# A change to a kernel

A Trainium2 kernel in raw Bass for eight cores. Each change is traced through the code before it is run; then its result is given, and at the end why.

## The inputs

From the reference program:

~~~python
D_MODEL = 1024
BATCH = 8
SEQ = 2048
DEPTH = 1
DEC_BATCH = 128
DEC_SEQ = 1
PAST_LEN = 16384
PAGE_SIZE = 128
PLE_DIM = 256
MIX_WIDTH = D_MODEL
GLA_HEADS = 4
GLA_WIDTH = MIX_WIDTH // 2
GLA_DV = GLA_WIDTH // GLA_HEADS
GLA_DK = GLA_DV // 2
GLA_RANK = 16
GLA_GATE_NORM = 16.0
GLA_CHUNK = 64
CONV_WIDTH = MIX_WIDTH - GLA_WIDTH
CONV_GROUPS = 8
CONV_K = 3
D_FF = ((8 * D_MODEL // 3 + 127) // 128) * 128
EPS = 1e-6
N_NORMS = 8
SPLIT_SIZES = (GLA_HEADS * GLA_DK, GLA_HEADS * GLA_DK, GLA_WIDTH, GLA_WIDTH, GLA_RANK, CONV_WIDTH, CONV_WIDTH, CONV_WIDTH)
IN_COLS = sum(SPLIT_SIZES)
kernel_name = "hymba_gla_shortconv_macaron_decoder_step"
def setup_inputs(seed: int = 0) -> dict:
    key = jax.random.key(seed)
    ks = jax.random.split(key, 24)
    nrm = lambda k, shape, scale: jax.random.normal(k, shape, jnp.float32) * scale
    D = D_MODEL
    return {
        "x_prompt": nrm(ks[0], (BATCH, SEQ, D), 1.0),
        "x_sample": nrm(ks[1], (DEC_BATCH, DEC_SEQ, D), 1.0),
        "state_gla": nrm(ks[2], (DEPTH, DEC_BATCH, GLA_HEADS, GLA_DK, GLA_DV), 1.0),
        "state_conv": nrm(ks[3], (DEPTH, DEC_BATCH, CONV_K - 1, CONV_WIDTH), 1.0),
        "p_prompt": nrm(ks[4], (DEPTH, BATCH, SEQ, PLE_DIM), 1.0),
        "p_sample": nrm(ks[5], (DEPTH, DEC_BATCH, DEC_SEQ, PLE_DIM), 1.0),
        "norm_g": 1.0 + nrm(ks[6], (DEPTH, N_NORMS, D), 0.05),
        "w_in": nrm(ks[7], (DEPTH, D, IN_COLS), D ** -0.5),
        "w_gate_up": nrm(ks[8], (DEPTH, GLA_RANK, GLA_HEADS * GLA_DK), GLA_RANK ** -0.5),
        "b_gate": nrm(ks[9], (DEPTH, GLA_HEADS * GLA_DK), 0.1),
        "gla_norm_g": 1.0 + nrm(ks[10], (DEPTH, GLA_DV), 0.05),
        "conv_w": nrm(ks[11], (DEPTH, CONV_K, CONV_WIDTH), CONV_K ** -0.5),
        "w_out": nrm(ks[12], (DEPTH, MIX_WIDTH, D), MIX_WIDTH ** -0.5),
        "ffn1_gate": nrm(ks[13], (DEPTH, D, D_FF), D ** -0.5),
        "ffn1_up": nrm(ks[14], (DEPTH, D, D_FF), D ** -0.5),
        "ffn1_down": nrm(ks[15], (DEPTH, D_FF, D), D_FF ** -0.5),
        "ffn2_gate": nrm(ks[16], (DEPTH, D, D_FF), D ** -0.5),
        "ffn2_up": nrm(ks[17], (DEPTH, D, D_FF), D ** -0.5),
        "ffn2_down": nrm(ks[18], (DEPTH, D_FF, D), D_FF ** -0.5),
        "w_ple_proj": nrm(ks[19], (DEPTH, PLE_DIM, D), PLE_DIM ** -0.5),
        "w_ple_gate": nrm(ks[20], (DEPTH, D, D), D ** -0.5),
    }
~~~

## The kernel

This version passes the check below. Parts that the changes do not touch are left out, as marked.

~~~python
import contextlib
import numpy as np
import concourse.bass as bass
import concourse.mybir as mybir
from concourse.bass_utils import run_bass_kernel_spmd
F32 = mybir.dt.float32
F32R = mybir.dt.float32r
AF = mybir.ActivationFunctionType
ALU = mybir.AluOpType
NCORES = 8
D = 1024
SEQ = 2048
NS = 16
# ... lines 14 to 16 left out
EPS = 1e-6
NTOK = SEQ + NS
TILES = [344] * 6
# ... lines 20 to 26 stand in the diff
C_W = 392
C_OD, C_OV, C_UN, C_LN, C_NI = 0, 128, 256, 384, 512
CR_W = 640
class Ref:
    __slots__ = ("base", "lo", "hi", "ap")
    def __init__(self, base, lo, hi, ap):
        self.base, self.lo, self.hi, self.ap = base, lo, hi, ap
class Buf:
    def __init__(self, name, t, P, W):
        self.name, self.t, self.P, self.W = name, t, P, W
    def v(self, lo, hi, p0=0, p1=None, r=False, a=None, sl=None):
        p1 = self.P if p1 is None else p1
        ap = self.t[p0:p1, lo:hi]
        if r:
            ap = ap.bitcast(F32R)
        if a is not None:
            ap = ap.rearrange("p (a b) -> p a b", a=a)
# ... lines 44 to 49 stand in the diff
        self.streams = {e: [] for e in ("pe", "act", "dve", "pool", "sp")}
        self.seq = {e: 0 for e in COMPUTE}
        self.esem = {e: stack.enter_context(nc.semaphore("s_" + e)) for e in COMPUTE}
        self.dsem, self.dcount = {}, {}
        self.known = {e: {} for e in self.streams}
        self.recs = {}
        self.out_tokens = []
        self.psum_names = set()
        self.done = {}
# ... lines 59 to 64 stand in the diff
    def psum(self, name):
        t = self.stack.enter_context(self.nc.psum_tensor("ps_" + name, [128, 512], F32))
        self.psum_names.add(name)
        return Buf(name, t, 128, 512)
    def _deps_read(self, r, deps, eng):
        ps = r.base in self.psum_names
        for rec in self.recs.get(r.base, []):
# ... lines 72 to 105 left out
    def _reg_write(self, w, tok):
        lst = [rec for rec in self._split(w.base, w.lo, w.hi) if not (w.lo <= rec[0] and rec[1] <= w.hi)]
        lst.append([w.lo, w.hi, tok, {}])
        self.recs[w.base] = lst
    def ready(self, eng, reads, writes):
        deps = set()
        for r in reads:
            self._deps_read(r, deps, eng)
# ... lines 114 to 120 stand in the diff
        for w in writes:
            self._deps_write(w, deps)
        if dma is None:
            self.seq[eng] += 1
            tok = ("e", eng, self.seq[eng])
        else:
            if dma not in self.dsem:
                self.dsem[dma] = self.stack.enter_context(self.nc.semaphore("d_" + dma))
# ... lines 129 to 133 left out
        if dma is None:
            if dur is None:
                dur = 0.19 + 0.00094 * min(width, 1376)
# ... lines 137 to 149 left out
        for d in deps:
            key = (d[0], d[1])
# ... lines 152 to 156 left out
        for key, val in need.items():
# ... lines 158 to 166 left out
    def finish_waits(self, eng="sp"):
# ... lines 168 to 172 left out
    def emit(self, block):
        prog = self
        def sem(key):
            return prog.esem[key[1]] if key[0] == "e" else prog.dsem[key[1]]
        def run(engname, e):
            for waits, fn, tok, ndma in prog.streams[engname]:
                for key, val in waits:
                    e.wait_ge(sem(key), val)
# ... lines 181 to 206 left out
class Tile:
    def __init__(self, idx, t0, n, ns):
        self.idx, self.t0, self.n, self.ns = idx, t0, n, ns
        self.npr = n - ns
        self.chunks = []
        lo = 0
        while lo < self.npr:
            hi = min(self.npr, lo + 128)
            self.chunks.append((lo, hi))
            lo = hi
        o = {}
        o["om"] = 0
        o["E"] = 8 * n
        o["kt"] = 10 * n
        o["qtz"] = 12 * n
        o["vt"] = 16 * n
        o["Einv"] = 16 * n
        o["sp"] = 18 * n
        o["kz"] = 16 * n + max(512 * len(self.chunks), 2 * n + 256 * len(self.chunks))
        o["p"] = 8 * n
        self.o = o
        self.words = max(NJ * n, o["kz"] + 512)
class Stream:
    def __init__(self, name, h, xn, W, rs, rq, sq, sb):
# ... lines 231 to 238 stand in the diff
        self.uc = None
        self.rel = 0
        self.nsq = 0
# ... lines 242 to 247 stand in the diff
        return nc.dram_tensor(name, list(shape), F32, kind="ExternalInput").ap()
    def dout(name, shape):
        return nc.dram_tensor(name, list(shape), F32, kind="ExternalOutput").ap()
# ... lines 251 to 253 left out
    sc_d = din("sc", (128, 4 * 2 * NS))
# ... lines 255 to 282 left out
    NMAX = max(TILES)
    WMAX = max(t.words for t in tiles)
    with contextlib.ExitStack() as stack:
        P = Prog(nc, stack)
        cst = P.sbuf("cst", 128, C_W)
        csr = P.sbuf("csr", 128, CR_W)
# ... lines 289 to 298 left out
        tbs = [P.sbuf(f"tb{i}", 128, 512) for i in range(2)]
        ucxs = [P.sbuf(f"ucx{i}", 128, NMAX + 2) for i in range(2)]
# ... lines 301 to 303 left out
        banks = [P.psum(f"bank{i}") for i in range(8)]
        streams = []
# ... lines 306 to 315 left out
        WR = P.sbuf("wring", 128, RW)
        block = stack.enter_context(nc.Block())
        rot = {"bank": 0, "ta": 0, "tb": 0, "am": 0, "oq": 0, "uc": 0}
        def ring(key, items):
            t = items[rot[key] % len(items)]
            rot[key] += 1
            return t
        held = set()
# ... lines 324 to 330 stand in the diff
                held.add(b.name)
            return b
        def hold():
            while 6 - len(held) < 2:
                yield None
            return nb(True)
        def drop(b):
            held.discard(b.name)
        def ta():
            return ring("ta", tas)
        def tb():
            return ring("tb", tbs)
        def dma_in(eng, name, dst, src):
            P.op(eng, lambda e: e.dma_start(out=dst.ap, in_=src), writes=[dst], dma=name)
        def dma_out(name, dst_ap, src):
            P.op("sp", lambda e: e.dma_start(out=dst_ap, in_=src.ap), reads=[src], dma=name, is_output=True)
        def mms(groups, cover, extra=()):
            def fn(e):
                for out, pairs, first, last in groups:
                    n_ = len(pairs)
                    for i, (a, b) in enumerate(pairs):
                        ins = e.matmul(out.ap, a.ap, b.ap, start=(first and i == 0), stop=(last and i == n_ - 1))
                return ins
            rd = list(extra)
# ... lines 355 to 360 left out
        def mm(out, pairs, first=True, last=True):
            mms([(out, pairs, first, last)], out)
        def transposes(items, cover):
            def fn(e):
                for out, in_, idn in items:
                    ins = e.transpose(out.ap, in_.ap, idn.ap)
                return ins
            rd = []
# ... lines 369 to 371 left out
        def act(out, in_, func, bias=None, scale=None):
            kw, rd = {}, [in_]
            for k, v in (("bias", bias), ("scale", scale)):
                if v is not None:
                    kw[k] = v.ap if isinstance(v, Ref) else v
                    if isinstance(v, Ref):
                        rd.append(v)
            table = "silu" if func in (AF.Silu, AF.Tanh) else "ln" if func in (AF.Ln, AF.Exp) else None
            P.op("act", lambda e: e.activation(out=out.ap, in_=in_.ap, func=func, **kw), reads=rd, writes=[out], table=table)
        def tt(out, in0, in1, op, eng="dve"):
            P.op(eng, lambda e: e.tensor_tensor(out=out.ap, in0=in0.ap, in1=in1.ap, op=op), reads=[in0, in1], writes=[out])
        def stt(out, in0, scalar, in1, op0, op1):
            sc = scalar.ap if isinstance(scalar, Ref) else scalar
            rd = [in0, in1] + ([scalar] if isinstance(scalar, Ref) else [])
# ... lines 386 to 393 stand in the diff
            else:
                P.op(eng, lambda e: e.tensor_copy(out=out.ap, in_=in_.ap), reads=[in_], writes=[out])
        def memset(ref, val=0.0, eng="dve"):
            P.op(eng, lambda e: e.memset(ref.ap, val), writes=[ref])
        ident = lambda k=128: cst.v(C_ID, C_ID + k, 0, k)
        eps1 = cst.v(C_EPS, C_EPS + 1)
        eps4 = cst.v(C_EPS + 1, C_EPS + 2)
        lneps = cst.v(C_EPS + 2, C_EPS + 3)
        gvec = lambda g, c, half=False: (nglh if half else ngl).v(g * 8 + c, g * 8 + c + 1)
# ... lines 403 to 433 left out
        def pump(limit=None):
            freed = min(s.rel for s in streams)
            while wst["issued"] < len(order):
# ... lines 437 to 449 left out
                dst = WR.v(lo, lo + words, r=True)
                src = d[blk * 128:(blk + 1) * 128, w0:w1]
                P.op("pool", (lambda o, s: lambda e: e.dma_start(out=o.ap, in_=s))(dst, src), reads=gate0 if i == 2 else (), writes=[dst],
                     dma=f"ws{i % NWS}")
        def get(S, d, blk, w0=0):
            i = S.wi
            assert order[i][0] is d and order[i][1] == blk and order[i][2] == w0, (i, blk)
            while True:
                pump()
                if i < wst["issued"]:
                    break
                yield None
            S.wi += 1
            base, top = place[i]
            w = lambda lo, hi: WR.v(base + lo, base + hi, r=True)
            w.all = WR.v(base, top)
            return w
# ... lines 467 to 489 stand in the diff
            return Ref(ref.base, ref.lo, ref.hi, ref.ap.rearrange("p (a b) -> p a b", a=2))
# ... lines 491 to 499 stand in the diff
        def nsq(S, n, pair=False):
            if pair:
                S.nsq += S.nsq % 2
            k = S.nsq % 4
            S.nsq += 2 if pair else 1
            return S.sq.v(k * n, (k + (2 if pair else 1)) * n, r=True)
        def half_of(q, n, k):
            return Ref(q.base, q.lo + k * n, q.lo + (k + 1) * n, q.ap[:, k * n:(k + 1) * n])
        def stat(S, q, n, first, last):
# ... lines 509 to 516 stand in the diff
                stat(S, q, n, seen[0] == 0, seen[0] == total - 1)
                seen[0] += 1
# ... lines 519 to 559 stand in the diff
            mm(bank.v(0, n), [(w(lo + k * 128, lo + (k + 1) * 128), xv(S, k, n)) for k in range(8)])
# ... lines 561 to 571 stand in the diff
                release(S)
                w = yield from get(S, fA_d[f], j, 0)
                bg_ = yield from hold()
                yield from unit(S, w, n, 0, bg_)
                release(S)
                t = tgate(S, n)
                def gate(bg_=bg_, t=t):
                    tt(t, bg_.v(0, n), S.rs.v(0, n), ALU.mult)
# ... lines 580 to 600 stand in the diff
                       first=(half == 0), last=(half == 1))
                    release(S)
                def out(m=m, bk=bk):
                    flush(S, n, pend, seen, 9, 3)
                    evac(S, T, m, bk, gpost, True, pend)
                    drop(bk)
                    if m == 4:
                        flush(S, n, pend, seen, 9, 3)
                        t = ta().v(0, n)
                        act(t, S.rs.v(0, n), AF.Ln)
# ... lines 611 to 618 stand in the diff
        gk = {"k": 0}
        def conv_unit(S, T, c, k):
            n = T.n
            if k == 0:
                while T.idx > 0 and not conv_done[T.idx - 1][c]:
                    yield None
            d, w0 = ((wca_d, 0), (wca_d, 1024), (wcb_d, 0))[k]
            w = yield from get(S, d, c, w0)
# ... lines 627 to 633 stand in the diff
            elif k == 1:
                tt(u.v(2, 2 + n), b_.v(0, n), u.v(2, 2 + n), ALU.mult)
            else:
                conv_tail(S, T, c, b_)
            drop(b_)
# ... lines 639 to 663 left out
        def gla_norm(bo, w, osq_ref, eng="act"):
# ... lines 665 to 673 left out
        def mixer(S, T):
# ... lines 675 to 679 left out
            for hh in range(2):
                q0 = 64 * (1 - hh)
                memset(Ref(W.name, o["qtz"], o["qtz"] + 4 * n,
                           W.t[q0:q0 + 64, o["qtz"]:o["qtz"] + 4 * n].rearrange("p (a b) -> p a b", a=4)[:, hh:4:2, :]), 0.0)
# ... lines 684 to 690 stand in the diff
            for i in range(4):
                w = yield from get(S, wg_d, i // 2, (i % 2) * 1024)
                bk = yield from hold()
                yield from unit(S, w, n, 0, bk)
                release(S)
                def out(i=i, bk=bk):
                    t = tgate(S, n)
# ... lines 698 to 705 stand in the diff
                       bt.v(0, 512))
            for k, (lo, hi, smp) in enumerate(secs):
                cp(S.rT.v(k, k + 1, 0, hi - lo), bt.v(k * 128, k * 128 + 1, 0, hi - lo))
            drop(bt)
# ... lines 710 to 730 left out
            for pp in range(2):
                bk = nb()
                groups = []
                for k, (lo, hi, smp) in enumerate(secs):
                    c = hi - lo
                    col = C_NI if smp else C_UN
                    groups.append((bk.v(lo, hi), [(sps[k](pp * 128, (pp + 1) * 128, c), csr.v(col, col + c, 0, c, r=True))], True, True))
                mms(groups, bk.v(0, n))
                act(wv_(S, T, "Einv", pp * n, (pp + 1) * n), bk.v(0, n), AF.Exp, scale=-1.0)
                act(wv_(S, T, "E", pp * n, (pp + 1) * n), bk.v(0, n), AF.Exp)
            yield from conv_chunk(S, T, 1)
            tt(two(I2r, n), two(I2, n), both(S.rs.v(0, n), n), ALU.mult)
            for pp in range(2):
                w = yield from get(S, wkq_d, 0, pp * 1024)
# ... lines 745 to 751 stand in the diff
                drop(bk)
            tt(two(I2r, n), two(E2, n), both(S.rs.v(0, n), n), ALU.mult)
            for pp in range(2):
                w = yield from get(S, wkq_d, 1, pp * 1024)
# ... lines 756 to 762 stand in the diff
                        wv_(S, T, "Einv", pp * n, pp * n + npr, p0, p0 + 64, r=False), ALU.mult, ALU.mult)
                    if ns:
                        stt(wv_(S, T, "qtz", hd * n + npr, (hd + 1) * n, p0, p0 + 64), bk.v(npr, n, p0, p0 + 64), 0.125,
                            S.rs.v(npr, n, p0, p0 + 64), ALU.mult, ALU.mult)
                drop(bk)
# ... lines 768 to 784 left out
            def kz_build(lo, hi):
# ... lines 786 to 789 left out
                dst = W.t[0:c, o["kz"]:o["kz"] + 512].bitcast(F32R).rearrange("p (a q d) -> p a q d", a=2, q=4)[:, :, 0:4:3, :]
                src = bt.t[0:c, 0:256].rearrange("p (a q d) -> p a q d", a=2, q=2)
                P.op("act", lambda e: e.activation(out=dst, in_=src, func=AF.Copy), reads=[bt.v(0, 256)],
                     writes=[W.v(o["kz"], o["kz"] + 512)])
            def step_a(s):
# ... lines 795 to 801 left out
                dst = am.t[0:c, 0:512].bitcast(F32R).rearrange("p (a b) -> p a b", a=4)[:, :, 0:c]
                src = ba.t[0:c, 0:512].rearrange("p (a b) -> p a b", a=4)[:, :, 0:c]
# ... lines 804 to 880 left out
            for s in range(nch):
# ... lines 882 to 890 left out
                bo, oq = step_c(s, am)
# ... lines 892 to 911 left out
            pend, seen = [], [0]
            ks = [4, 5, 6, 7, 0, 1, 2, 3]
            for m in range(8):
                w = yield from get(S, wo_d, m // 2, (m % 2) * 1024)
                bk = yield from hold()
                yield pe([W.v(0, 8 * n), w.all], [bk.v(0, n)])
                flush(S, n, pend, seen, 8, 1)
                mm(bk.v(0, n), [(w(k * 128, (k + 1) * 128), wv_(S, T, "om", k * n, (k + 1) * n)) for k in ks])
                release(S)
                def out(m=m, bk=bk):
# ... lines 922 to 929 stand in the diff
            W, o = S.W, T.o
            kz_build(npr, n)
            kept = S.sq.v(0, 512, 0, NS, r=True)
            act(kept, W.v(o["kz"], o["kz"] + 512, 0, NS), AF.Copy)
            bo = S.sb
# ... lines 935 to 940 left out
            def decay(g, pp):
# ... lines 942 to 945 left out
                P.op("dve", lambda e: e.tensor_tensor(out=sg.ap.rearrange("p (a b) -> p a b", a=G), in0=sn.ap.rearrange("p (a b) -> p a b", a=G), in1=ab, op=ALU.mult),
                     reads=[sn, W.v(o["E"], o["E"] + 2 * n)], writes=[sg])
                return sg, sn
            spread(0)
            for g in range(ng):
# ... lines 951 to 953 left out
                new = []
                for pp in range(2):
                    sg, sn = decay(g, pp)
                    bk = yield from hold()
                    base = (g % 2) * 1024
                    prs = []
                    for hh in range(2):
                        hd = 2 * pp + hh
                        rv = S.xn.t[0:NS, base:base + 512 * G].bitcast(F32R).rearrange("p (a b) -> p a b", a=G)[:, :, hd * 128:(hd + 1) * 128]
                        prs.append((S.sq.v(pp * 256 + hh * 128, pp * 256 + (hh + 1) * 128, 0, NS, r=True),
# ... lines 964 to 970 stand in the diff
                yield "unit"
                for pp in range(2):
                    sg, sn = new[pp]
                    yield pe([sn])
                    groups = []
                    for b in range(G):
                        bb = g * G + b
                        q2 = Ref(W.name, o["qtz"], o["qtz"] + 4 * n,
                                 W.t[:, o["qtz"]:o["qtz"] + 4 * n].bitcast(F32R).rearrange("p (a b) -> p a b", a=4)[:, 2 * pp:2 * pp + 2, npr + bb])
                        col = (pp * NS + bb) * 2
                        groups.append((bo.v(col, col + 2), [(WR.v(sg.lo + b * 128, sg.lo + (b + 1) * 128, r=True), q2)], True, True))
                    mms(groups, bo.v(0, 64))
# ... lines 983 to 989 stand in the diff
            t2 = gla_norm(bo, 64, oq)
            for hd in range(4):
                pp, hh = hd // 2, hd % 2
                src = t2.t[:, 0:64].rearrange("p (a b c) -> p a b c", a=2, b=NS)[:, pp, :, hh]
                P.op("dve", (lambda a_, b_, c_: lambda e: e.tensor_tensor(out=a_, in0=b_, in1=c_, op=ALU.mult))(
                    W.t[:, hd * n + npr:(hd + 1) * n].bitcast(F32R), W.t[:, hd * n + npr:(hd + 1) * n], src),
                    reads=[W.v(hd * n + npr, (hd + 1) * n), t2.v(0, 64)], writes=[W.v(hd * n + npr, (hd + 1) * n)])
# ... lines 997 to 1079 stand in the diff
                        w = yield from get(S, wpg_d, m // 2, q * 1024)
                        ws.append(w)
                    wp_ = yield from get(S, wpp_d, m // 2)
                q = m % 2
                bg_ = yield from hold()
# ... lines 1085 to 1090 stand in the diff
                    release(S)
                t = tgate(S, n)
                def gate(bg_=bg_, t=t):
                    tt(t, bg_.v(0, n), S.rs.v(0, n), ALU.mult)
                    act(t, t, AF.Tanh, scale=0.5)
                    drop(bg_)
                def out(m=m, bp_=bp_, t=t):
                    omr = lambda r: S.W.v(m * n, (m + 1) * n, r=r)
                    stt(omr(True), t, 1.0, bp_.v(0, n), ALU.add, ALU.mult)
                    drop(bp_)
                    flush(S, n, pend, seen, 8, 3)
# ... lines 1102 to 1119 stand in the diff
        dma_in("sp", "c_cst", cst.v(0, C_W), cst_d[:, :])
        dma_in("pool", "c_csr", csr.v(0, CR_W, r=True), csr_d[:, :])
        pump(2)
        for c in range(8):
            load_h(streams[1], tiles[1], c)
        gate0 = [streams[1].h.v(0, 8 * tiles[1].n)]
# ... lines 1126 to 1128 left out
        ts(nglh.v(0, 64), ngl.v(0, 64), 0.5, 0.0, ALU.mult, ALU.add)
        progs = [stream_prog(streams[0], tiles[0::2]), stream_prog(streams[1], tiles[1::2])]
        asks = [None, None]
# ... lines 1132 to 1137 stand in the diff
                alive[k] = False
                asks[k] = None
# ... lines 1140 to 1183 stand in the diff
                steps = 1
                dma_in("sp", "c_sm", sm.v(0, 16), sm_d[:, :])
                dma_in("sp", "c_bg", bgb.v(0, 256), bg_d[:, :])
                dma_in("sp", "c_sc", scb.v(0, 4 * 2 * NS), sc_d[:, :])
                dma_in("pool", "c_wgu", wgu.v(0, 256, r=True), wgu_d[:, :])
                dma_in("pool", "c_wr", wrs.v(0, 128, r=True), wr_d[:, :])
        assert all(s.wi == len(order) for s in streams)
        P.finish_waits("sp")
# ... lines 1192 to 1196 left out
def _prep_shared(inp):
# ... lines 1198 to 1200 left out
    csr = np.zeros((128, CR_W), f32)
# ... lines 1202 to 1260 left out
        sc = inp["state_conv"][0, c * NS:(c + 1) * NS]
# ... lines 1262 to 1275 left out
~~~

## The check

Each version is built for the chip and then run in the instruction-level simulator with its race detector on. The run must end, and the outputs must be finite and agree with the reference within bounds. A version can fail by a data race, a semaphore race, a deadlock, NaN or inf, wrong values, a read of memory that it has not written, or a refusal by the build. The simulator fills memory that was never written with NaN and refuses most reads of bytes that still belong to an earlier tile.

## Change 1, to the kernel above

~~~diff
--- before.py
+++ after.py
@@ -20,7 +20,7 @@
 AHEAD = 6.0
 RUN = 20.0
 URGE = 2.0
-DEEP = 2.5
+LOOK = 0.4
 NWS = 20
 COMPUTE = ("pe", "act", "dve", "pool")
 C_ID, C_MK, C_ONE, C_EPS = 0, 128, 256, 384
@@ -44,6 +44,11 @@
             if sl is not None:
                 ap = ap[:, :, sl[0]:sl[1]]
         return Ref(self.name, lo, hi, ap)
+class Op:
+    __slots__ = ("eng", "fn", "reads", "writes", "kw", "before", "after", "prio", "due")
+    def __init__(self, eng, fn, reads, writes, kw, prio):
+        self.eng, self.fn, self.reads, self.writes, self.kw, self.prio = eng, fn, reads, writes, kw, prio
+        self.before, self.after, self.due = set(), [], None
 class Prog:
     def __init__(self, nc, stack):
         self.nc, self.stack = nc, stack
@@ -59,6 +64,8 @@
         self.free = {e: 0.0 for e in self.streams}
         self.link = 0.0
         self.table = None
+        self.pending = []
+        self.prio = 0.0
     def sbuf(self, name, P, W):
         t = self.stack.enter_context(self.nc.sbuf_tensor("sb_" + name, [P, W], F32))
         return Buf(name, t, P, W)
@@ -114,7 +121,52 @@
         for w in writes:
             self._deps_write(w, deps)
         return max([self.done.get(d, 0.0) for d in deps if not (d[0] == "e" and d[1] == eng == "pe")] + [0.0]) + 0.1
-    def op(self, eng, fn, reads=(), writes=(), dma=None, ndma=1, is_output=False, dur=None, table=None):
+    def clash(self, reads, writes, op):
+        for w in writes:
+            for o in op.reads + op.writes:
+                if w.base == o.base and (w.base in self.psum_names or (w.lo < o.hi and o.lo < w.hi)):
+                    return True
+        for r in reads:
+            for o in op.writes:
+                if r.base == o.base and (r.base in self.psum_names or (r.lo < o.hi and o.lo < r.hi)):
+                    return True
+        return False
+    def blocked(self, reads, writes):
+        return any(self.clash(reads, writes, o) for o in self.pending)
+    def op(self, eng, fn, reads=(), writes=(), **kw):
+        reads, writes = list(reads), list(writes)
+        if eng in ("pe", "pool"):
+            self.settle([o for o in self.pending if self.clash(reads, writes, o)])
+            return self.emit_op(eng, fn, reads, writes, **kw)
+        new = Op(eng, fn, reads, writes, kw, self.prio)
+        for o in self.pending:
+            if self.clash(reads, writes, o):
+                new.before.add(o)
+                o.after.append(new)
+        self.pending.append(new)
+    def settle(self, ops):
+        for o in ops:
+            if o in self.pending:
+                self.settle(sorted(o.before, key=self.pending.index))
+                self.emit_pending(o)
+    def emit_pending(self, o):
+        self.pending.remove(o)
+        for a in o.after:
+            a.before.discard(o)
+        self.emit_op(o.eng, o.fn, o.reads, o.writes, **o.kw)
+    def pick(self):
+        best = None
+        for o in self.pending:
+            if o.before:
+                continue
+            if o.due is None:
+                o.due = self.ready(o.eng, o.reads, o.writes)
+            t = max(o.due, self.free[o.eng])
+            key = (t if o.due > self.free[o.eng] + 0.15 else self.free[o.eng], o.due - o.prio)
+            if best is None or key < best[0]:
+                best = (key, t, o)
+        return best
+    def emit_op(self, eng, fn, reads=(), writes=(), dma=None, ndma=1, is_output=False, dur=None, table=None):
         deps = set()
         for r in reads:
             self._deps_read(r, deps, eng)
@@ -231,8 +283,6 @@
         self.name, self.h, self.xn, self.W, self.rs, self.rq, self.sq, self.sb = name, h, xn, W, rs, rq, sq, sb
         self.wi = 0
         self.rT = None
-        self.tasks = []
-        self.lazy = []
         self.tg = None
         self.ntg = 0
         self.pin = None
@@ -242,6 +292,8 @@
         self.work = 0.0
         self.end = 0.0
         self.stage = 0
+        self.far = False
+        self.tail = None
 def build_program():
     nc = bass.Bass("TRN2", target_bir_lowering=False)
     def din(name, shape):
@@ -324,7 +376,8 @@
         cur = [streams[0]]
         last = {}
         def nb(hold=False):
-            b = min((b_ for b_ in banks[2:] if b_.name not in held), key=lambda b_: (P.ready("pe", [], [b_.v(0, 512)]), last.get(b_.name, 0)))
+            b = min((b_ for b_ in banks[2:] if b_.name not in held),
+                    key=lambda b_: (P.blocked([], [b_.v(0, 512)]), P.ready("pe", [], [b_.v(0, 512)]), last.get(b_.name, 0)))
             rot["bank"] += 1
             last[b.name] = rot["bank"]
             if hold:
@@ -386,8 +439,12 @@
             P.op("dve", lambda e: e.scalar_tensor_tensor(out=out.ap, in0=in0.ap, scalar=sc, in1=in1.ap, op0=op0, op1=op1),
                  reads=rd, writes=[out])
         def ts(out, in0, s1, s2, op0, op1):
-            P.op("dve", lambda e: e.tensor_scalar(out=out.ap, in0=in0.ap, scalar1=s1, scalar2=s2, op0=op0, op1=op1),
-                 reads=[in0], writes=[out])
+            rd = [in0] + ([s1] if isinstance(s1, Ref) else [])
+            sc = s1.ap if isinstance(s1, Ref) else s1
+            if op1 is None:
+                P.op("dve", lambda e: e.tensor_scalar(out=out.ap, in0=in0.ap, scalar1=sc, scalar2=None, op0=op0), reads=rd, writes=[out])
+            else:
+                P.op("dve", lambda e: e.tensor_scalar(out=out.ap, in0=in0.ap, scalar1=sc, scalar2=s2, op0=op0, op1=op1), reads=rd, writes=[out])
         def cp(out, in_, eng="dve"):
             if eng == "act":
                 act(out, in_, AF.Copy)
@@ -467,23 +524,26 @@
         def release(S):
             S.rel = S.wi if S.pin is None else min(S.wi, S.pin)
             pump()
-        def later(S, eng, reads, fn, urge=0.0):
-            S.tasks.append((eng, reads, fn, urge))
-        def run_task(S):
-            eng, reads, fn, urge = S.tasks.pop(0)
+        def later(fn, prio=0.0):
+            keep, P.prio = P.prio, P.prio + prio
             fn()
-        def run_lazy(S):
-            eng, reads, fn, urge = S.lazy.pop(0)
-            fn()
-        def drain(S):
-            while S.tasks:
-                run_task(S)
+            P.prio = keep
         def xall(S, n):
-            return S.xn.v(0, 8 * n)
+            return S.W.v(10 * n, 18 * n) if S.far else S.xn.v(0, 8 * n)
         def hv(S, c, n):
             return S.h.v(c * n, (c + 1) * n)
         def xv(S, c, n, r=True):
-            return S.xn.v(c * n, (c + 1) * n, r=r)
+            return S.W.v((10 + c) * n, (11 + c) * n, r=r) if S.far else S.xn.v(c * n, (c + 1) * n, r=r)
+        def raw(S, c, n, w=1, r=True):
+            return S.W.v((10 + c) * n, (10 + c + w) * n, r=r) if S.far else S.xn.v(c * n, (c + w) * n, r=r)
+        def hid_slot(S, j, n):
+            if S.far:
+                if j < 8:
+                    return S.xn.v(j * n, (j + 1) * n, r=True)
+                k = 18 + j - 8 if j < 12 else 8 + j - 12 if j < 14 else j - 14
+            else:
+                k = j
+            return S.W.v(k * n, (k + 1) * n, r=True)
         def wv_(S, T, name, lo, hi, p0=0, p1=128, r=True, **kw):
             return S.W.v(T.o[name] + lo, T.o[name] + hi, p0, p1, r=r, **kw)
         def two(ref, n):
@@ -491,9 +551,7 @@
         def both(ref, n):
             return Ref(ref.base, ref.lo, ref.hi, ref.ap.unsqueeze(1).to_broadcast([128, 2, n]))
         def pe(reads, writes=(), hot=False):
-            return ("pe", reads, writes, hot)
-        def other(eng, reads, writes=(), urge=0.0):
-            return (eng, reads, writes, urge)
+            return (list(reads), list(writes), hot)
         def tgate(S, n):
             S.ntg += 1
             return S.tg[S.ntg % 2].v(0, n)
@@ -509,8 +567,10 @@
             mm(S.sb.v(0, n), [(csr.v(C_OD, C_OD + 128, r=True), q)], first, last)
         def rsq(S, n, dst, eps):
             t = ta().v(0, n)
+            P.prio = URGE
             act(t, S.sb.v(0, n), AF.Ln, bias=eps)
             act(dst.v(0, n), t, AF.Exp, scale=-0.5)
+            P.prio = 0.0
         def flush(S, n, pend, seen, total, keep=0):
             while len(pend) > keep:
                 q = pend.pop(0)
@@ -519,41 +579,39 @@
         def boundary(S, T, pend, seen, total, gpre, eps):
             n = T.n
             if pend:
-                yield pe(pend, hot=True)
+                yield pe(pend, [S.sb.v(0, n)], True)
                 flush(S, n, pend, seen, total)
             rsq(S, n, S.rq, eps)
             nxt, cnt = [], [0]
-            added = [False] * 8
             def add_pair(c):
-                u = S.xn.v(c * n, (c + 2) * n, r=True)
-                un = S.xn.v(c * n, (c + 2) * n)
+                u = raw(S, c, n, 2)
+                un = raw(S, c, n, 2, r=False)
                 hp = S.h.v(c * n, (c + 2) * n)
                 tt(two(u, n), two(un, n), both(S.rq.v(0, n), n), ALU.mult)
                 tt(hp, hp, un, ALU.add)
-                added[c] = True
             for c in range(0, 8, 2):
-                later(S, "dve", [S.rq.v(0, n), S.xn.v(c * n, (c + 2) * n)], (lambda c_: lambda: add_pair(c_))(c), URGE)
+                P.prio = URGE + 8 - c
+                add_pair(c)
+            S.far = False
             for c in range(0, 8, 2):
-                while not added[c]:
-                    yield None
+                P.prio = URGE + 8 - c
                 hp = S.h.v(c * n, (c + 2) * n)
-                yield other("act", [hp], (), URGE)
                 q = nsq(S, n, True)
                 act(q, hp, AF.Square)
                 for k in range(2):
                     act(xv(S, c + k, n), hv(S, c + k, n), AF.Identity, scale=gvec(gpre, c + k))
                 nxt += [half_of(q, n, 0), half_of(q, n, 1)]
                 if c >= 2:
-                    yield pe(nxt[0:2], hot=True)
+                    yield pe(nxt[0:2], [S.sb.v(0, n)], True)
                     flush(S, n, nxt, cnt, 8, 2)
-            yield pe(nxt, hot=True)
+            yield pe(nxt, [S.sb.v(0, S.sb.W)], True)
             flush(S, n, nxt, cnt, 8)
             rsq(S, n, S.rs, eps1)
         def evac(S, T, m, bank, g, half, pend):
             n = T.n
             q = nsq(S, n)
             act(q, bank.v(0, n), AF.Square)
-            act(xv(S, m, n), bank.v(0, n), AF.Identity, scale=gvec(g, m, half))
+            act(raw(S, m, n), bank.v(0, n), AF.Identity, scale=gvec(g, m, half))
             pend.append(q)
         def unit(S, w, n, lo, bank, hold=True):
             yield pe([xall(S, n), w.all], [bank.v(0, n)])
@@ -561,11 +619,16 @@
         def enter_stage(S, n, products):
             S.stage += 1
             S.end = S.work + products * n * 0.456e-3
-        def ffn(S, T, f, gpost, gnext):
+        def ffn(S, T, f, gpost, gnext, fetch=None, early=None):
             n = T.n
-            hid = lambda j: S.W.v(j * n, (j + 1) * n, r=True)
+            hid = lambda j: hid_slot(S, j, n)
             enter_stage(S, n, 16 * NJ + 176)
             for j in range(NJ):
+                if early is not None and j >= 8 and j < 16:
+                    early(S, T, j - 8)
+                if j == 1 and S.tail is not None:
+                    yield from S.tail()
+                    S.tail = None
                 w = yield from get(S, fA_d[f], j, 1024)
                 bu_ = yield from hold()
                 yield from unit(S, w, n, 0, bu_)
@@ -580,21 +643,16 @@
                     act(t, t, AF.Silu)
                     drop(bg_)
                 def gated(j=j, bu_=bu_, t=t):
-                    while S.lazy:
-                        run_lazy(S)
                     tt(hid(j), bu_.v(0, n), t, ALU.mult)
                     drop(bu_)
-                later(S, "dve", [bg_.v(0, n), S.rs.v(0, n)], gate)
-                later(S, "dve", [bu_.v(0, n), t], gated)
+                later(gate)
+                later(gated)
             pend, seen = [], [0]
-            drain(S)
             for m in range(8):
                 bk = yield from hold()
                 for half in range(2):
-                    if half:
-                        drain(S)
                     w = yield from get(S, fB_d[f], 2 * m + half)
-                    yield pe([S.W.v(half * 11 * n, (half + 1) * 11 * n), w.all] + (pend if half else []), [bk.v(0, n)])
+                    yield pe([hid(half * 11 + kk) for kk in range(11)] + [w.all] + (pend if half else []), [bk.v(0, n)])
                     if half:
                         flush(S, n, pend, seen, 9)
                     mm(bk.v(0, n), [(w(kk * 128, (kk + 1) * 128), hid(half * 11 + kk)) for kk in range(11)],
@@ -611,8 +669,9 @@
                         q = nsq(S, n)
                         act(q, t, AF.Exp, scale=-2.0, bias=lneps)
                         pend.append(q)
-                later(S, "act", [bk.v(0, n)], out)
-            drain(S)
+                later(out)
+            if fetch is not None:
+                fetch()
             yield from boundary(S, T, pend, seen, 9, gnext, 0.0)
         gla_done = [False] * len(tiles)
         conv_done = [[False] * 4 for _ in tiles]
@@ -627,7 +686,6 @@
             b_ = yield from hold()
             yield from unit(S, w, n, 0, b_)
             release(S)
-            yield other("dve", [b_.v(0, n)])
             u = S.uc
             if k == 0:
                 tt(u.v(2, 2 + n), b_.v(0, n), S.rq.v(0, n), ALU.mult)
@@ -684,7 +742,6 @@
             bk = yield from hold()
             yield pe([xall(S, n)], [bk.v(0, n)])
             mm(bk.v(0, n, 0, 16), [(wrs.v(c * 16, (c + 1) * 16, r=True), xv(S, c, n)) for c in range(8)])
-            yield other("dve", [bk.v(0, n), S.rs.v(0, n)])
             tt(W.v(o["kz"], o["kz"] + n, 0, 16, r=True), bk.v(0, n, 0, 16), S.rs.v(0, n, 0, 16), ALU.mult)
             drop(bk)
             tt(S.rq.v(0, n), S.rs.v(0, n), S.rs.v(0, n), ALU.mult)
@@ -698,8 +755,7 @@
                     tt(t, bk.v(0, n), S.rs.v(0, n), ALU.mult)
                     act(wv_(S, T, "om", i * n, (i + 1) * n), t, AF.Silu)
                     drop(bk)
-                later(S, "dve", [bk.v(0, n), S.rs.v(0, n)], out)
-            drain(S)
+                later(out)
             bt = yield from hold()
             yield pe([S.rs.v(0, n), W.v(o["kz"], o["kz"] + n)], [bt.v(0, 512)])
             transposes([(bt.v(k * 128, (k + 1) * 128, 0, hi - lo), S.rs.v(lo, hi), ident()) for k, (lo, hi, smp) in enumerate(secs)],
@@ -745,7 +801,6 @@
                 bk = yield from hold()
                 yield from unit(S, w, n, 0, bk)
                 release(S)
-                yield other("dve", [bk.v(0, n)])
                 tt(wv_(S, T, "kt", pp * n, pp * n + npr), bk.v(0, npr), wv_(S, T, "Einv", pp * n, pp * n + npr, r=False), ALU.mult)
                 if ns:
                     tt(wv_(S, T, "kt", pp * n + npr, (pp + 1) * n), bk.v(npr, n), S.rs.v(npr, n), ALU.mult)
@@ -756,7 +811,6 @@
                 bk = yield from hold()
                 yield from unit(S, w, n, 0, bk)
                 release(S)
-                yield other("dve", [bk.v(0, n)])
                 for hh in range(2):
                     hd, p0 = 2 * pp + hh, hh * 64
                     stt(wv_(S, T, "qtz", hd * n, hd * n + npr, p0, p0 + 64), bk.v(0, npr, p0, p0 + 64), 0.125,
@@ -922,8 +976,7 @@
                     flush(S, n, pend, seen, 8, 3)
                     evac(S, T, m, bk, 3, False, pend)
                     drop(bk)
-                later(S, "act", [bk.v(0, n)], out)
-            drain(S)
+                later(out)
             yield from boundary(S, T, pend, seen, 8, 4, eps1)
         def sample_gla(S, T, sgs, kz_build):
             n, npr = T.n, T.npr
@@ -964,7 +1017,6 @@
                                     Ref(S.xn.name, base, base + 512 * G, rv)))
                     yield pe([S.xn.v(base, base + 512 * G)], [bk.v(0, 256)])
                     mm(bk.v(0, 256), prs)
-                    yield other("dve", [bk.v(0, 256)])
                     tt(sg, sn, bk.v(0, 256), ALU.add)
                     drop(bk)
                     new.append((sg, sn))
@@ -983,7 +1035,6 @@
                     dma_out("o_glas%d_%d" % (pp, g), glas_d[pp, :, g * 256:(g + 1) * 256], sn)
             S.pin = None
             oq = S.xn.v(0, 64, r=True)
-            yield other("act", [bo.v(0, 64)], [oq])
             act(oq, bo.v(0, 64), AF.Square)
             yield "unit"
             yield pe([oq])
@@ -997,83 +1048,59 @@
         def load_p(S, T):
             for k2 in range(2):
                 dma_in("pool", "pin%d%s" % (k2, S.name), wv_(S, T, "p", k2 * T.n, (k2 + 1) * T.n), p_d[k2 * 128:(k2 + 1) * 128, T.t0:T.t0 + T.n])
-        stage_x = tbs + ucxs
         def x_src(T, c):
             return x_d[c * 128:(c + 1) * 128, T.t0:T.t0 + T.n]
         def load_h(S, T, c):
             dma_in("sp", "hin%d%s" % (c, S.name), hv(S, c, T.n), x_src(T, c))
-        def load_s(T, c):
-            t = stage_x[c % 4]
-            dma_in("sp", "xs_" + t.name, t.v(0, T.n), x_src(T, c))
-        def enter_chunk(S, T, c, nxt):
-            n = T.n
-            xr = stage_x[c % 4].v(0, n)
-            act(xv(S, c, n), xr, AF.Identity, scale=gvec(0, c))
-            q = nsq(S, n)
-            act(q, xr, AF.Square)
-            nxt.append(q)
-            if c + 4 < 8:
-                load_s(T, c + 4)
-        owner = [None]
+        def load_x(S, T):
+            for c in range(8):
+                dst = S.W.v((10 + c) * T.n, (11 + c) * T.n, r=True)
+                src = x_src(T, c).bitcast(F32R)
+                dma_in("sp", "xin%d%s" % (c, S.name), dst, src)
         def enter(S, T):
             n = T.n
             nxt, cnt = [], [0]
             for c in range(8):
-                yield other("act", [hv(S, c, n)])
                 act(xv(S, c, n), hv(S, c, n), AF.Identity, scale=gvec(0, c))
                 q = nsq(S, n)
-                act(q, hv(S, c, n), AF.Square)
+                tt(q, hv(S, c, n), hv(S, c, n), ALU.mult)
                 nxt.append(q)
                 if c >= 1:
-                    yield pe([nxt[0]], hot=True)
+                    yield pe([nxt[0]], [S.sb.v(0, S.sb.W)], True)
                     flush(S, T.n, nxt, cnt, 8, 1)
-            yield pe(nxt, hot=True)
+            yield pe(nxt, [S.sb.v(0, S.sb.W)], True)
             flush(S, T.n, nxt, cnt, 8)
             rsq(S, T.n, S.rs, eps1)
-        def turn(S, T, pend, seen, N):
+        def turn(S, T, pend, seen):
             n = T.n
-            nxt, cnt = [], [0]
-            yield pe(pend, hot=True)
+            yield pe(pend, [S.sb.v(0, n)], True)
             flush(S, n, pend, seen, 8)
             rsq(S, n, S.rq, eps4)
-            if N is not None and owner[0] is not S:
-                while owner[0] is not None:
-                    yield None
-                owner[0] = S
-                for c in range(4):
-                    load_s(N, c)
             for c in range(8):
-                if N is not None:
-                    yield other("act", [stage_x[c % 4].v(0, n)], [xv(S, c, n)])
-                    enter_chunk(S, N, c, nxt)
-                    if c >= 1:
-                        yield pe([nxt[0]], hot=True)
-                        flush(S, n, nxt, cnt, 8, 1)
                 def leave(c=c):
                     om = S.W.v(c * n, (c + 1) * n)
                     stt(S.W.v(c * n, (c + 1) * n, r=True), om, gvec(7, c), S.rq.v(0, n), ALU.mult, ALU.mult)
                     tt(hv(S, c, n), hv(S, c, n), om, ALU.add)
                     dma_out("oy%d%s" % (c, S.name), y_d[c * 128:(c + 1) * 128, T.t0:T.t0 + n], hv(S, c, n))
-                    if N is not None:
-                        load_h(S, N, c)
-                S.lazy.append(("dve", [S.rq.v(0, n), S.W.v(c * n, (c + 1) * n)], leave, -URGE))
-            if N is not None:
-                owner[0] = None
-                yield pe(nxt, hot=True)
-                flush(S, n, nxt, cnt, 8)
-                rsq(S, n, S.rs, eps1)
-            else:
-                while S.lazy:
-                    yield None
+                later(leave, -URGE)
         def ple(S, T, N):
             n = T.n
             enter_stage(S, n, 80)
             pend, seen = [], [0]
+            bx, xq, xseen = None, [], [0]
+            if N is not None:
+                bx = yield from hold()
+            def xsum(keep):
+                while len(xq) > keep:
+                    mm(bx.v(0, n), [(csr.v(C_OD, C_OD + 128, r=True), xq.pop(0))], xseen[0] == 0, xseen[0] == 7)
+                    xseen[0] += 1
+            def xprep(c):
+                xr = S.W.v((10 + c) * n, (11 + c) * n)
+                q = S.W.v((18 + c % 4) * n, (19 + c % 4) * n, r=True)
+                act(q, xr, AF.Square)
+                ts(S.W.v((10 + c) * n, (11 + c) * n, r=True), xr, gvec(0, c), None, ALU.mult, None)
+                xq.append(q)
             for m in range(8):
-                if N is not None and owner[0] is None:
-                    owner[0] = S
-                    for c in range(4):
-                        load_s(N, c)
                 if m % 2 == 0:
                     ws = []
                     for q in range(2):
@@ -1085,6 +1112,9 @@
                 bp_ = yield from hold()
                 yield from unit(S, ws[q], n, 0, bg_)
                 flush(S, n, pend, seen, 8, 2)
+                if N is not None:
+                    xsum(2)
+                    xprep(m)
                 yield pe([wp_.all, wv_(S, T, "p", 0, 2 * n)], [bp_.v(0, n)])
                 mm(bp_.v(0, n), [(wp_((q * 2 + k) * 128, (q * 2 + k + 1) * 128), wv_(S, T, "p", k * n, (k + 1) * n)) for k in range(2)])
                 if q == 1:
@@ -1102,18 +1132,33 @@
                     sqr = nsq(S, n)
                     act(sqr, omr(False), AF.Square)
                     pend.append(sqr)
-                later(S, "dve", [bg_.v(0, n), S.rs.v(0, n)], gate)
-                later(S, "dve", [bp_.v(0, n), t], out)
-            drain(S)
-            yield from turn(S, T, pend, seen, N)
+                later(gate)
+                later(out)
+            if N is None:
+                yield from turn(S, T, pend, seen)
+                return
+            yield pe(xq, [bx.v(0, n)], True)
+            xsum(0)
+            P.prio = URGE
+            t = ta().v(0, n)
+            act(t, bx.v(0, n), AF.Ln, bias=eps1)
+            act(S.rs.v(0, n), t, AF.Exp, scale=-0.5)
+            P.prio = 0.0
+            drop(bx)
+            S.far = True
+            S.tail = lambda: turn(S, T, pend, seen)
         def stream_prog(S, mine):
             yield from enter(S, mine[0])
             for k, T in enumerate(mine):
-                yield from ffn(S, T, 0, 1, 2)
+                yield from ffn(S, T, 0, 1, 2, None, load_h if k else None)
                 yield from mixer(S, T)
-                yield from ffn(S, T, 1, 5, 6)
-                load_p(S, T)
-                yield from ple(S, T, mine[k + 1] if k + 1 < len(mine) else None)
+                N = mine[k + 1] if k + 1 < len(mine) else None
+                def fetch(T=T, N=N):
+                    load_p(S, T)
+                    if N is not None:
+                        load_x(S, N)
+                yield from ffn(S, T, 1, 5, 6, fetch)
+                yield from ple(S, T, N)
         dma_in("sp", "c_ngl", ngl.v(0, 64), ngl_d[:, :])
         for c in range(8):
             load_h(streams[0], tiles[0], c)
@@ -1132,6 +1177,7 @@
         alive = [True, True]
         def step(k):
             cur[0] = streams[k]
+            P.prio = 0.0
             try:
                 asks[k] = next(progs[k])
             except StopIteration:
@@ -1140,44 +1186,40 @@
                 streams[k].rel = len(order)
                 pump()
         steps = 0
-        while any(alive):
+        while any(alive) or P.pending:
             for k in range(2):
                 if alive[k] and asks[k] is None:
                     step(k)
             now = P.free["pe"]
+            soon = P.pick()
+            if soon is not None and soon[1] <= now + LOOK:
+                P.emit_pending(soon[2])
+                continue
             best = None
             for k in range(2):
-                S = streams[k]
-                for queue, code in ((S.tasks, 2), (S.lazy, 4)):
-                    if queue:
-                        eng, rd, fn, urge = queue[0]
-                        r = max(P.ready(eng, rd, []), P.free[eng] - (DEEP if urge > 0 else 0.3))
-                        rank = (0, 0, r - urge) if r <= now + 0.2 else (1, r - urge, k)
-                        if best is None or rank < best[0]:
-                            best = (rank, k + code)
-                if not alive[k] or asks[k] is None or len(S.tasks) > 4:
+                if not alive[k] or asks[k] is None:
                     continue
-                eng, rd, wr, hot = asks[k]
-                r = P.ready(eng, rd, wr)
-                if eng != "pe":
-                    r = max(r, P.free[eng] - (DEEP if hot > 0 else 0.3))
-                if r <= now + (0.2 if eng != "pe" else 0.0):
+                rd, wr, hot = asks[k]
+                if P.blocked(rd, wr):
+                    continue
+                r = P.ready("pe", rd, wr)
+                if r <= now:
                     lead = streams[0].work - streams[1].work
                     if streams[0].stage != streams[1].stage:
                         want = k == 1
                     else:
                         want = (k == 0) == (lead < AHEAD or streams[0].end - streams[0].work < RUN)
-                    rank = (0, 0, r - hot) if eng != "pe" else (0, 1 if hot else 2 if want else 3, r)
+                    rank = (0, 1 if hot else 2 if want else 3, r)
                 else:
                     rank = (1, r, k)
                 if best is None or rank < best[0]:
                     best = (rank, k)
+            if soon is not None and (best is None or (best[0][0] == 1 and soon[1] <= best[0][1])):
+                P.emit_pending(soon[2])
+                continue
             if best is None:
                 steps += 1
                 assert steps < 100000, "both streams wait"
-                continue
-            if best[1] > 1:
-                (run_task if best[1] < 4 else run_lazy)(streams[best[1] % 2])
                 continue
             step(best[1])
             if steps == 0 and streams[0].wi == 1:
~~~

### Trace

1. Hunks in order.
- Constants: `DEEP` goes, `LOOK = 0.4` comes.
- `Op` class and `Prog.pending`, `Prog.prio`: builder-side bookkeeping.
- `clash`, `blocked`, `op`, `settle`, `emit_pending`, `pick`: act, dve and sp ops are queued; pe and pool ops are emitted at once after settling their clashes. The old `op` becomes `emit_op`.
- `Stream`: `tasks`, `lazy` go; `far`, `tail` come.
- `nb`: prefers a bank that no pending op touches.
- `ts`: a Ref scalar and `op1=None`.
- `later`, `xall`, `xv`, `raw`, `hid_slot`: with `far`, normalized x lives in W blocks 10 to 17 and hidden blocks 0 to 7 live in xn.
- `boundary`, `evac`, `ffn`, `conv_unit`, `mixer`, `sample_gla`: `other` yields go, `fetch` and `early` come.
- `load_x`: new sp DMAs into W blocks 10 to 17, semaphores `xin{c}{S}`. `stage_x` and `load_s` go.
- `ple`, `turn`, `stream_prog`: bank `bx`, `xprep`, and the tail moved into the next ffn.
- Main loop: chooses between pending ops and stream steps.

2. Order among queued ops. Could a queued op be emitted before one it depends on? A new op gets `new.before.add(o)` for every pending clash, covering read against write, write against read and write against write. `pick` skips an op while `o.before` is non-empty, and `settle` recurses through `before`. A pe or pool op settles its own clashes first. Then `emit_op` takes semaphore deps from the records in emission order, which respects each clash. PSUM clashes go by whole bank. The cached `o.due` can be stale, but it only ranks. This closes at `if o.before: continue`.

3. End of queue. The loop is `while any(alive) or P.pending`, and `finish_waits("sp")` follows it, so no output DMA is left queued. `dma` and `is_output` travel in `**kw` through `emit_op(..., **o.kw)`. Closures in `act`, `tt`, `stt`, `ts` and `dma_in` capture function arguments, so late execution sees the same values.

4. Block map with n = 344 and NJ = 22 (far = True, the second and later tiles' first ffn). j = 0..7 goes to xn blocks 0..7; j = 8..11 to W 18..21; j = 12, 13 to W 8, 9; j = 14..21 to W 0..7. x occupies W 10..17. The four sets are disjoint and W has at least 22n words. W 18..21 held `xprep` squares, whose readers are the `bx` matmuls, all emitted by `xsum(0)`. W 8, 9 held `p`, read by earlier pe ops. W 0..7 hold the old tile's `om`, read by `leave`. `leave` ops are created in `S.tail()` at j == 1, before j = 14, and the write of `hid(14)` clashes with them. No collision.

5. Does `early` overwrite h too soon? At j = 8, `load_h(S, T, 0)` writes h block 0. `leave(c=0)` was queued at j = 1 with its `tt` and its `dma_out` reading that block; the load clashes with them and is ordered. At j = 15 block 7 follows the same path. `boundary` reads h after j = 21, so each block is written by then. Closed.

6. `boundary` in the far state: `raw` gives W 10 + c for the add, then `S.far = False` and `xv` writes xn. The xn blocks hold hidden blocks 0..7, read by the down matmuls already emitted. The Act write depends on them through the records. Closed.

7. Banks. In `ple` each stream holds `bx`, then `bg_` and `bp_`. `hold` waits while `6 - len(held) < 2`, so at most five are held. With both streams at `bx` and `bg_`, four are held; one takes `bp_` (five), and `later(gate)`, `later(out)` run `fn` at once and drop two. The other then proceeds. No circular wait.

8. Sum in `bx`: `xsum(2)` at m = 3 issues the first matmul with `xseen[0] == 0`, the last comes at `xseen[0] == 7` after `xsum(0)`. At m = 4 the square goes to W 18 again, whose matmul was issued at m = 3. Eight products, one group, in a bank that is held throughout. Closed.

9. `ts` in `xprep`: scalar `gvec(0, c)` is a `[128, 1]` fp32 operand in SBUF, input and output in SBUF, one op. The Trainium skill (VectorE) permits a [P, 1] scalar read per partition. It runs in place at equal addresses after `act(q, xr, ...)` has read the raw x; that write-after-read is a clash. Closed.

10. `load_x`. The lines are `dst = S.W.v((10 + c) * T.n, (11 + c) * T.n, r=True)`, `src = x_src(T, c).bitcast(F32R)` and `dma_in("sp", "xin%d%s" % (c, S.name), dst, src)`. For c = 0 the destination is W[:, 3440:3784] and for c = 7 W[:, 5848:6192], 128 by 344, which matches the source shape. Writers and readers: fetched after the second ffn's down matmuls, read by `xprep`. Addresses are sound. The dtype is the question: is a float32r destination legal from the sp queue?

11. `P.op("sp", ...)` ends in `e.dma_start` on the sync engine, which is HWDGE. The page "DMA: Bandwidth & Descriptors" of the Trainium skill says cast during DMA is for SWDGE from GpSimd only, that a float32r source is read as float32, so that a float32r destination always casts, and that this is enforced at build time. The source bitcast therefore does not make the two sides equal: the source counts as float32, the destination as float32r.

12. Against the other DMAs: `c_csr`, `c_wgu`, `c_wr`, the weight ring (`WR.v(lo, lo + words, r=True)`) and `pin` with `wv_` default `r=True` all go through "pool". The printed sp loads, `c_cst`, `c_ngl`, `c_sm`, `c_bg`, `c_sc`, `load_h` and the removed `load_s`, have plain F32 destinations. `load_x` is the only printed sp DMA with `r=True`. Nothing downgrades the AP: `Buf.v` applies `ap.bitcast(F32R)` and `dma_in` passes `dst.ap` unchanged.

13. Is it reached? `stream_prog` calls `load_x(S, N)` in `fetch` whenever `N is not None`. With six tiles, `tiles[0::2]` gives each stream three, so two calls of eight DMAs per stream. The builder executes `fn` when it emits streams, on every schedule, before any simulation.

14. Remaining: the removed `other` yields only steered ranking; semaphore waits come from `emit_op`. `xin` adds 16 semaphores while the four `xs_` ones go; the total cannot be formed from printed lines.

15. Weighing: scheduling, block map, banks and sums close. The DMA of step 11 is certain and is met at build, before any run. The forecast is a refusal of the sp-queue DMA with float32r destination as a cast outside GpSimd.

Verdict before the run: the build refuses it (chance of passing: 10 in 100).

### Result

The version was refused by the build.

~~~text
ValueError: only gpsimd can initiate dmas that cast (dtypes that differ, or float32r to float32r), but attempted to cast in_=AP(tensor=DRamTensorHandle(name='x', shape=VecI64([1024, 2064]), dtype=dt.float32r, base_partition=0, manual_sbuf_range=None, manual_base_name=None, donated_from=None), offset=688, ap=[[2064, 128], [1, 344]], const_val=None, runtime_checks=(), dep_tracking_offset=None) to out=AP(tensor=SBTensorHandle(name='sb_WA', shape=VecI64([128, 7568]), dtype=dt.float32r, base_partition=0, manual_sbuf_range=None, manual_base_name=None, donated_from=None), offset=3440, ap=[[7568, 128], [1, 344]], const_val=None, runtime_checks=(), dep_tracking_offset=None)
  line 256, in emit: @block.sync
  line 258, in _: run("sp", e)
  line 235, in run: res = fn(e)
  line 397, in <lambda>: P.op(eng, lambda e: e.dma_start(out=dst.ap, in_=src), writes=[dst], dma=name)
~~~

## Trying a fix

Step 11 found this fault: the refused `e.dma_start` under `@block.sync` is `load_x` for c = 0, offset=3440 in `sb_WA`, float32r on both sides. The repair here is to issue it from GpSimd, as `load_p` does, keeping W's rounded writes; no other printed sp load has it.

~~~diff
--- before.py
+++ after.py
@@ -1056,6 +1056,5 @@
             for c in range(8):
                 dst = S.W.v((10 + c) * T.n, (11 + c) * T.n, r=True)
-                src = x_src(T, c).bitcast(F32R)
-                dma_in("sp", "xin%d%s" % (c, S.name), dst, src)
+                dma_in("pool", "xin%d%s" % (c, S.name), dst, x_src(T, c))
         def enter(S, T):
             n = T.n
~~~

The DMA now has the form of `load_p`: a plain F32 source and a float32r destination from the pool queue, where casts are allowed. `op` settles clashing pending work and emits at once; its waits name only earlier emitted operations, so the shared queue closes no cycle. The semaphore count stays as in change 1. Remaining risks are the new queue and faults hidden behind the refusal. Chance of passing: 77 in 100.

The patched version passed the check.

The check passed: the `load_x` DMAs are accepted from gpsimd, and nothing hidden behind the refusal fails it. The patch cures the fault for the check and keeps the change's scheduler. Only `load_x` leaves its queue, because `op` emits a pool operation at once. It gives up a separate sync queue: the eight loads per call now share the pool queue with the weight ring. The forecast's claim about cycles rests partly on left-out lines of `emit_op` and was not isolated by the run, and the patched version was not run on a chip. No other printed place needs mending.

## Why change 1 failed

The rule is the one in the Trainium skill's DMA page: casts during DMA are for GpSimd only, and a float32r destination always casts. A bitcast of the source to float32r therefore does not remove the cast. Before the change, `load_s` used sp too, but into plain F32 views `t.v(0, T.n)`, and ScalarE's `act(xv(S, c, n), xr, ...)` made the float32r copy.

On a chip. The build refuses this version, so no program exists and nothing reaches a chip.

The trace in hindsight. The forecast was right, and by the real cause. Steps 10 to 12 decided it: destination view, engine, and the sense of a float32r source. Recounted and holding: blocks 10 to 17 end at 6192, two calls of eight DMAs per stream, 16 `xin` names against four `xs_` names, first `bx` matmul at m = 3. The refusal itself left the queue order and the block map untested; the patched version keeps them, except that `load_x` goes to pool without being queued, and passed. Step 14's semaphore total rests on left-out lines; the pass shows that it fits. No second fault showed.

To carry over. When a change adds or moves a DMA whose source and destination dtypes differ, or whose destination view is float32r, check that gpsimd issues it; a bitcast of the source to float32r does not make it a plain copy.
